# A change to a kernel

A Trainium2 kernel in raw Bass. Each change is traced through the code before it is run; then its result is given, and at the end why.

## The inputs

From the reference program:

~~~python
D_MODEL = 1024
BATCH = 1
SEQ = 256
DEPTH = 2
DEC_BATCH = 1
DEC_SEQ = 1024
PAST_LEN = 512
GRID_W = 64
MLA_HEADS = 4
QK_NOPE = 128
QK_ROPE = 64
V_HEAD = 128
Q_RANK = 256
KV_RANK = 128
MLA_WIDTH = MLA_HEADS * V_HEAD
CONV_GROUPS = 4
CONV_WIDTH = 256
CONV_K = 3
CMLP_GROUPS = 4
CMLP_WIDTH = 256
CHUNK = 128
MIX_WIDTH = MLA_WIDTH + CONV_WIDTH + CMLP_WIDTH
IN_WIDTH = Q_RANK + KV_RANK + QK_ROPE + 3 * CONV_WIDTH + 2 * CMLP_WIDTH
N_EXPERTS = 16
EC_FACTOR = 2
EXPERT_FF = D_MODEL // 2
ROPE_BASE = 10000.0
EPS = 1e-6
Q_BLOCK = 128
kernel_name = "hybrid_mla_conv_gmlp_ec_diffusion_step"
_drawn_inputs = setup_inputs
def setup_inputs(seed: int = 0) -> dict:
    key = jax.random.key(seed)
    ks = jax.random.split(key, 26)
    f32 = jnp.float32
    def nrm(k, shape, scale):
        return jax.random.normal(k, shape, f32) * scale
    return {
        "x_prompt": nrm(ks[0], (BATCH, SEQ, D_MODEL), 1.0),
        "x_sample": nrm(ks[1], (DEC_BATCH, DEC_SEQ, D_MODEL), 1.0),
        "cache_ckv": nrm(ks[2], (DEC_BATCH, DEPTH, PAST_LEN, KV_RANK), 1.0),
        "cache_krope": nrm(ks[3], (DEC_BATCH, DEPTH, PAST_LEN, QK_ROPE), 1.0),
        "c": nrm(ks[4], (DEC_BATCH, D_MODEL), 1.0),
        "c_ctx": nrm(ks[5], (D_MODEL,), 1.0),
        "w_ada": nrm(ks[6], (DEPTH, D_MODEL, 6 * D_MODEL), 0.5 * D_MODEL ** -0.5),
        "b_ada": nrm(ks[7], (DEPTH, 6 * D_MODEL), 0.02),
        "norm1_g": 1.0 + nrm(ks[8], (DEPTH, D_MODEL), 0.05),
        "norm2_g": 1.0 + nrm(ks[9], (DEPTH, D_MODEL), 0.05),
        "w_in": nrm(ks[10], (DEPTH, D_MODEL, IN_WIDTH), D_MODEL ** -0.5),
        "q_norm_g": 1.0 + nrm(ks[11], (DEPTH, Q_RANK), 0.05),
        "kv_norm_g": 1.0 + nrm(ks[12], (DEPTH, KV_RANK), 0.05),
        "w_uq": nrm(ks[13], (DEPTH, Q_RANK, MLA_HEADS * (QK_NOPE + QK_ROPE)), Q_RANK ** -0.5),
        "w_ukv": nrm(ks[14], (DEPTH, KV_RANK, MLA_HEADS * (QK_NOPE + V_HEAD)), KV_RANK ** -0.5),
        "conv_w": nrm(ks[15], (DEPTH, CONV_K, CONV_WIDTH), CONV_K ** -0.5),
        "spatial_w": nrm(ks[16], (DEPTH, CMLP_GROUPS, CHUNK, CHUNK), CHUNK ** -0.5),
        "spatial_b": 1.0 + nrm(ks[17], (DEPTH, CMLP_GROUPS, CHUNK), 0.1),
        "w_out": nrm(ks[18], (DEPTH, MIX_WIDTH, D_MODEL), MIX_WIDTH ** -0.5),
        "w_router": nrm(ks[19], (DEPTH, D_MODEL, N_EXPERTS), D_MODEL ** -0.5),
        "w_gate": nrm(ks[20], (DEPTH, N_EXPERTS, D_MODEL, EXPERT_FF), D_MODEL ** -0.5),
        "w_up": nrm(ks[21], (DEPTH, N_EXPERTS, D_MODEL, EXPERT_FF), D_MODEL ** -0.5),
        "w_down": nrm(ks[22], (DEPTH, N_EXPERTS, EXPERT_FF, D_MODEL), EXPERT_FF ** -0.5),
        "final_norm_g": 1.0 + nrm(ks[23], (D_MODEL,), 0.05),
    }
def setup_inputs(seed=0):
    import zlib
    import numpy as np
    out = dict(_drawn_inputs(seed))
    spreads = {}
    factors = {'cache_ckv': 7.129, 'cache_krope': 8.0, 'norm2_g': 3.54, 'q_norm_g': 8.0}
    for name, (base, spread) in spreads.items():
        noise = np.random.default_rng([zlib.crc32(name.encode()), seed]).standard_normal(out[name].shape)
        drawn = base * np.exp(spread * noise) if base else spread * noise
        out[name] = __import__('jax').numpy.asarray(drawn.astype(out[name].dtype))
    for name, factor in factors.items():
        out[name] = (out[name] * factor).astype(out[name].dtype)
    return out
~~~

## The kernel

This version passes the check below. Parts that the changes do not touch are left out, as marked.

~~~python
from contextlib import ExitStack
import numpy as np
import concourse.bass as bass
from concourse import mybir
F32 = mybir.dt.float32
U32 = mybir.dt.uint32
ALU = mybir.AluOpType
ACT = mybir.ActivationFunctionType
AX = mybir.AxisListType.X
P = 128
DEPTH, D = 2, 1024
NP, NS, PAST = 256, 1024, 512
T = NP + NS
NT = T // P
PT = NP // P
KD = D // P
HEADS, NOPE, ROPE, VH = 4, 128, 64, 128
QR, KVR = 256, 128
E, FF = 16, 512
CAP_P, CAP_S = 2 * NP // E, 2 * NS // E
SLOTS = CAP_P + CAP_S
EPS = 1e-6
SCALE = float(NOPE + ROPE) ** -0.5
# ... lines 24 to 30 left out
SLOT_DMAS = [19, 22, 18]
# ... lines 32 to 36 left out
NI = len(ITEMS)
# ... lines 38 to 44 left out
ROUNDS = ROUND_AT[-1]
# ... lines 46 to 58 left out
class Steps:
    def __init__(self, eng, sem):
        self.eng, self.sem, self.n = eng, sem, 0
    def done(self, ins):
        ins.then_inc(self.sem, 1)
        self.n += 1
        self.eng.wait_ge(self.sem, self.n)
# ... lines 66 to 74 left out
def backbone(nc, x_prompt, x_sample, cache_ckv, cache_krope, c, c_ctx, w_ada, b_ada, norm1_g, norm2_g, w_in,
             q_norm_g, kv_norm_g, w_uq, w_ukv, conv_w, spatial_w, spatial_b, w_out, w_router, w_gate, w_up,
             w_down, final_norm_g, rope_cos, rope_sin, rope_cos_t, rope_sin_t, y_prompt, y_sample, new_ckv, new_krope):
    x_dram = nc.dram_tensor("x_dram", (T, D), F32, kind="Internal").ap()
# ... lines 79 to 81 left out
    with ExitStack() as ctx:
        def sb(name, shape, dt=F32):
            return ctx.enter_context(nc.sbuf_tensor(name, shape, dt))
        def sem(name):
            return ctx.enter_context(nc.semaphore(name))
        ring = sb("ring", [P, 3, 4096])
        r1 = sb("r1", [P, 10240])
# ... lines 89 to 103 left out
        ss_act = sb("ss_act", [P, NT])
        eps = sb("eps", [P, 1])
# ... lines 106 to 109 left out
        stat = sb("stat", [P, 8])
# ... lines 111 to 123 left out
        gate_s = sb("gate_s", [P, E])
        gate_p = sb("gate_p", [P, E])
        idx_s = sb("idx_s", [P, E], U32)
        idx_g = sb("idx_g", [P, E + 2], U32)
        idx_q = sb("idx_q", [P, 4], U32)
        idx_p = sb("idx_p", [P, E], U32)
        jcol = sb("jcol", [P, 1])
        gcol = sb("gcol", [P, 1], U32)
        scol = sb("scol", [P, 2], U32)
# ... lines 133 to 135 left out
        PS = ctx.enter_context(nc.psum_tensor("PS", [P, 8, 512], F32))
        def psum(bank, n, rows=P):
            return PS[0:rows, bank, 0:n]
        def psum_wide(bank, n, rows=P):
            return PS[0:rows, :, :].rearrange("p b n -> p (b n)")[:, bank * 512:bank * 512 + n]
# ... lines 141 to 145 left out
        g1 = r1[:, 0:2048].rearrange("p (g d) -> p g d", g=2)
        g2s = r1[:, 2048:3072]
        g2p = r1[:, 3072:3328]
# ... lines 149 to 179 left out
        junk = mix[:, 0, 0:D]
# ... lines 181 to 191 left out
        XD = [r2[:, D * i:D * (i + 1)] for i in range(2)]
        XO = [r2[:, D * (2 + i):D * (3 + i)] for i in range(2)]
        junk_d = r2[:, 4096:5120]
        XN = [r2[:, D * (5 + i):D * (6 + i)] for i in range(2)]
        H2 = [r2[:, D * (7 + i):D * (8 + i)].rearrange("p (k t) -> p k t", k=KD) for i in range(2)]
        XS = r2[:, 0:D]
        XST = [r2[:, 2048 + 1280 * i:3328 + 1280 * i].rearrange("p (k s) -> p k s", k=KD) for i in range(2)]
        SG = r2[:, 4608:5248].rearrange("p (b s) -> p b s", b=4)
        HID = r2[:, 5248:5888].rearrange("p (b s) -> p b s", b=4)
        YES = r2[:, 6144:7168]
# ... lines 202 to 207 stand in the diff
        W_UQN = ring[:, 1, 0:1024].rearrange("p (k n) -> p k n", k=2)
        W_UQR = ring[:, 1, 1024:1536].rearrange("p (k n) -> p k n", k=2)
        W_UKV = ring[:, 1, 1536:2560]
        W_T = ring[:, 1, 2560:4096]
        W_OUT = [ring[:, LANDED[f"out{n}"][0], :].rearrange("p (k n) -> p k n", k=KD) for n in range(2)]
        W_G = ring[:, 0, :].rearrange("p (k n) -> p k n", k=KD)
        W_U = ring[:, 1, :].rearrange("p (k n) -> p k n", k=KD)
        W_D = ring[:, 2, :].rearrange("p (k n) -> p k n", k=4)
# ... lines 216 to 241 left out
        landed = [sem(f"unit_landed{i}") for i in range(3)]
# ... lines 243 to 321 left out
        xsp_copied = sem("xsp_copied")
        up_half = sem("up_half")
        down_p_summed = sem("down_p_summed")
        route_ready = sem("route_ready")
        gcol_ready = sem("gcol_ready")
        scol_ready = sem("scol_ready")
        xs_landed = sem("xs_landed")
        xs_turned = sem("xs_turned")
        xst_ready = sem("xst_ready")
        xst_ready2 = sem("xst_ready2")
        gate_summed = sem("gate_summed")
        silu_ready = sem("silu_ready")
        up_summed = sem("up_summed")
        hid_ready = sem("hid_ready")
        down_summed = sem("down_summed")
        ys_ready = sem("ys_ready")
        yp_ready = sem("yp_ready")
        yp_added = sem("yp_added")
        ye_added = sem("ye_added")
        dve_own = sem("dve_own")
        pool_waited = sem("pool_waited")
# ... lines 343 to 348 stand in the diff
        block = ctx.enter_context(nc.Block())
        def at(layer, per_layer, n):
            return layer * per_layer + n
        x_tiles = x_dram.rearrange("(t p) d -> t p d", p=P)
        xn_tiles = xn_dram.rearrange("(t p) d -> t p d", p=P)
        xnp_tiles = xnp_dram.rearrange("(t p) d -> t p d", p=P)
        x_quarters = x_dram.rearrange("t (j c) -> (t j) c", j=4)
# ... lines 356 to 365 left out
        def _(sp):
# ... lines 367 to 374 left out
            def unit(slot, *pairs):
                for dst, src in pairs:
                    sp.dma_start(dst, src).then_inc(landed[slot], 16)
            def rows_done(l):
                sp.wait_ge(xs_landed, (l + 1) * 16 * (E + 2))
                sp.wait_ge(xst_ready, at(l, E + 1, E + 1))
                sp.wait_ge(xst_ready2, at(l, E + 1, E + 1))
                sp.wait_ge(xsp_copied, at(l, E + 1, E + 1))
            for l in range(DEPTH):
# ... lines 384 to 390 left out
                sp.wait_ge(gate_summed, l * E + 1)
# ... lines 392 to 394 left out
                sp.wait_ge(up_summed, l * E + 1)
                unit(1, (W_IN[1], w_in_src[l, :, :, 1216:1728]))
                sp.wait_ge(down_summed, l * E + 1)
# ... lines 398 to 401 left out
                else:
                    sp.wait_ge(yp_added, at(l, 16 * E, 16))
# ... lines 404 to 406 left out
                if l:
                    sp.wait_ge(ye_added, at(l, 16 * E, 16))
# ... lines 409 to 448 left out
                    sp.dma_start(xnp_tiles[tile] if tile < PT else xn_tiles[tile - PT], XN[t % 2])\
                        .then_inc(xn_stored[t % 2], 16)
                sp.wait_ge(out_summed, at(l, NT, NT))
                with sp.Fori(0, E) as e:
                    sp.wait_ge(gate_summed, l * E + e + 1)
                    unit(0, (W_G, w_g_src[l, e]))
                    sp.wait_ge(up_summed, l * E + e + 1)
# ... lines 456 to 472 stand in the diff
            pool.memset(ada_b0, 0.0).then_inc(ada_zeroed, 1)
            pool.memset(ident[:, :], 0.0).then_inc(flip_zero, 1)
            pool.wait_ge(flip_zero, 1)
            pool.affine_select(out=ident[:, :], in_=ident[:, :], compare_op=ALU.not_equal, fill=1.0, base=0,
                               pattern=[[-1, P]], channel_multiplier=1).then_inc(ident_ready, 1)
            pool.memset(ones[:, :], 1.0).then_inc(ident_ready, 1)
            pool.memset(eps[:, :], EPS).then_inc(ident_ready, 1)
            pool.memset(idx_g[:, :], 0).then_inc(ident_ready, 1)
# ... lines 481 to 494 left out
            for j in range(4):
                pool.dma_start(ada_b0[32 * j:32 * j + 2, :].rearrange("p (n c) -> p n c", n=4),
                               ada_bsrc[0, j:j + 1, 0:4, :].to_broadcast([2, 4, P])).then_inc(ada0_bias, 16)
            for l in range(DEPTH):
                for dst, src in ((vec_rows[0:8, l, :], norm1_g[l].rearrange("(k p) -> k p", p=P)),
# ... lines 500 to 504 left out
                    pool.dma_start(dst, src).then_inc(vec_landed, 16)
            for signal, l in ((yp_added, 0), (ye_added, 1)):
                pool.dma_start(gkv_all[:, l, :], kv_norm_g[l][None, :].to_broadcast([P, KVR])).then_inc(signal, 16)
            for l in range(DEPTH):
                pool.dma_start(w_r_all[:, l, :, :], w_router[l].rearrange("(k p) e -> p k e", p=P)).then_inc(wr_landed, 16)
            def stand_alone():
                pool.sem_inc(pool_waited, 1)
            for l in range(DEPTH):
                pool.wait_ge(yp_added, at(l, 16 * E, 16))
                pool.wait_ge(ye_added, at(l, 16 * E, 16))
                for dst, src in ((raw_ckv, cache_ckv[0, l].rearrange("(t p) d -> p t d", p=P)),
                                 (raw_kr[:, :, 0:ROPE], cache_krope[0, l].rearrange("(t p) d -> p t d", p=P)),
                                 (raw_kr[:, :, ROPE:P], cache_krope[0, l].rearrange("(t p) d -> p t d", p=P))):
                    pool.dma_start(dst, src).then_inc(cache_landed, 16)
# ... lines 519 to 539 left out
                pool.dma_start(g2s, mod_dram[l, 1:2, 5 * D:6 * D].to_broadcast([P, D])).then_inc(g_landed, 16)
                for j in range(4):
                    pool.dma_start(g2p[32 * j:32 * j + 32, :],
                                   mod_dram[l, 0:1, 5 * D + 256 * j:5 * D + 256 * (j + 1)].to_broadcast([32, 256]))\
# ... lines 544 to 548 left out
                for q in range(4):
                    pool.indirect_dma_start(XQ[q], None, xnp_dram, bass.IndirectOffsetOnAxis(idx_q[:, q:q + 1], 0))\
                        .then_inc(xq_landed[q], 16)
                def first_gather(e):
                    pool.indirect_dma_start(XS, None, xn_dram, bass.IndirectOffsetOnAxis(idx_g[:, e:e + 1], 0))\
                        .then_inc(xs_landed, 16)
                def gather(e):
                    pool.tensor_copy(gcol[:, :], idx_g[:, bass.ds(e, 1)]).then_inc(gcol_ready, 1)
                    pool.wait_ge(gcol_ready, l * E + e - 1)
                    stand_alone()
                    pool.indirect_dma_start(XS, None, xn_dram, bass.IndirectOffsetOnAxis(gcol[:, :], 0))\
                        .then_inc(xs_landed, 16)
                def add_prompt_slots(e, par):
                    pool.tensor_copy(XST[par][:, :, CAP_S:SLOTS], XSP[:, :, bass.ds(e * CAP_P, CAP_P)])\
                        .then_inc(xsp_copied, 1)
                pool.wait_ge(route_ready, at(l, 1, 1))
                first_gather(0)
                pool.wait_ge(xsp_ready, at(l, 4, 4))
# ... lines 567 to 599 stand in the diff
            for signal in (gate_summed, up_summed, down_summed):
                pe.sem_inc(signal, 1)
            pe.wait_ge(ident_ready, 7)
            pe.wait_ge(c_landed, 32)
            pe.transpose(psum(7, 16), c_rows[:, :], ident[0:16, 0:16]).then_inc(c_turned, 1)
            pe.wait_ge(c_ready, 1)
            pe.wait_ge(cond_ready, 1)
            for n in range(ADA_FIRST):
# ... lines 608 to 614 left out
                if n == 1:
                    pe.wait_ge(vec_landed, 96 * DEPTH)
                    for l in range(DEPTH):
# ... lines 618 to 624 left out
            def unit_landed(l, name):
                slot, n = LANDED[name]
                pe.wait_ge(landed[slot], l * (16 * SLOT_DMAS[slot]) + 16 * n)
            for l in range(DEPTH):
# ... lines 629 to 698 left out
                for b, (name, u, c0) in enumerate(CONV_BLOCKS):
# ... lines 700 to 723 left out
                    else:
                        for r in ((0, 1) if b == 4 else (2, 3, 4)):
# ... lines 726 to 734 left out
                            if r >= 2:
# ... lines 736 to 738 left out
                                for j in range(4):
                                    m = 4 * (r - 2) + j
                                    src = W_UQN[:, m % 2, (m // 2) * P:(m // 2 + 1) * P] if m < 8 else \
# ... lines 742 to 855 left out
                def turn_out(n):
# ... lines 857 to 860 left out
                    done = turned(n + 1, 1, 0) - 1 if n + 1 < NI else ROUNDS
                    pe.wait_ge(pt_ready, at(l, ROUNDS, done))
# ... lines 863 to 986 left out
                def turn_affinity(t):
# ... lines 988 to 991 left out
                    src = aff_tok_p[:, tile, :] if tile < PT else aff_tok_s[:, tile - 6, :]
                    pe.transpose(PS[0:3 * E if tile < PT else 2 * E, 7, P:2 * P], src, ident[:, :]).then_inc(aff_turned, 1)
# ... lines 994 to 1052 left out
                pe.transpose(PS[:, 0, 0:2 * E], top_v[0:2 * E, CAP_P:SLOTS], ident[0:2 * E, 0:2 * E])
                pe.transpose(PS[:, 0, 2 * E:4 * E], top_f[0:2 * E, CAP_P:SLOTS], ident[0:2 * E, 0:2 * E]).then_inc(top_turned, 1)
                pe.wait_ge(lists_ready, at(l, 1, 1))
                pe.matmul(PS[:, 1, 0:2 * E], flip[:, :], lists[:, :, E:2 * E], start=True, stop=True)\
                    .then_inc(flip_summed, 1)
                turn_prompt_rows(3)
                pe.wait_ge(xsp_ready, at(l, 4, 4))
                pe.wait_ge(route_ready, at(l, 1, 1))
                def turn_rows(n):
                    pe.wait_ge(xs_landed, l * (16 * (E + 2)) + n * 16 + 16)
                    for k in range(KD):
                        ins = pe.transpose(PS[:, 6 + k // 4, (k % 4) * P:(k % 4 + 1) * P], XS[:, k * P:(k + 1) * P],
# ... lines 1065 to 1108 stand in the diff
            act.activation(c_t[:, :], psum(7, 16), ACT.Silu).then_inc(c_ready, 1)
            own = Steps(act, act_own)
            act.wait_ge(ident_ready, 7)
            def fetch_root():
                own.done(act.activation(stat[:, 0:1], eps[:, :], ACT.Sqrt))
            fetch_root()
            for l in range(DEPTH):
                mod_t, vec_t = mod_all[:, l, :], vec_all[:, l, :]
                scale1, scale2 = scale1_all[:, l, :, :], scale2_all[:, l, :, :]
                def root_mean_square(dst, src, scratch, t):
                    own.done(act.activation(scratch, src, ACT.Square, accum_out=ss_act[:, t:t + 1]))
                    return act.activation(dst, ss_act[:, t:t + 1], ACT.Sqrt, bias=eps[:, :], scale=1.0 / D)
# ... lines 1121 to 1124 left out
                def modulate_x(t):
                    g = 0 if t < PT else 1
                    act.wait_ge(h_turned, at(l, NT, t + 1))
                    for k in range(KD // 2):
                        ins = act.activation(hT[:, k, t * P:(t + 1) * P], PS[:, 2 * (t % 2), k * P:(k + 1) * P],
                                             ACT.Identity, bias=mod_t[:, g * 48 + k:g * 48 + k + 1],
                                             scale=scale1[:, g, k:k + 1])
# ... lines 1132 to 1136 left out
                for t in range(NT):
# ... lines 1138 to 1142 left out
                    act.activation(junk_q, PS[:, 4 + t % 2, 0:QR], ACT.Square, scale=float(QR) ** -0.5,
                                   accum_out=ss_lat[:, t, 0:1])
                    own.done(act.activation(junk_kv, PS[:, 4 + t % 2, QR:QR + KVR], ACT.Square,
                                            scale=float(KVR) ** -0.5, accum_out=ss_lat[:, t, 1:2]))
                    act.activation(rms_lat[:, t, :], ss_lat[:, t, :], ACT.Sqrt, bias=eps[:, :])\
                        .then_inc(latstat_ready, 1)
                for t in range(NT):
                    act.wait_ge(uv_summed, at(l, NT, t + 1))
                    act.activation(UV[:, t, :], psum(t % 4, 512), ACT.Copy).then_inc(uv_copied, 1)
                    if t == 2:
                        act.wait_ge(sp_turned, at(l, 1, 1))
                        act.activation(WST, psum(6, 512), ACT.Copy).then_inc(sp_ready, 1)
                    if t == 3:
                        act.wait_ge(cache_turned, at(l, 1, 1))
                        act.activation(CKV[:, NP:NP + PAST], psum(7, 512), ACT.Copy).then_inc(cache_ready, 1)
# ... lines 1158 to 1164 left out
                for b in (0, 2):
                    act.wait_ge(conv_summed, at(l, NC, b + 1))
                    act.activation(Y[b // 2], psum_wide(0, T), ACT.Copy).then_inc(gc_copied, 1)
# ... lines 1168 to 1173 left out
                act.activation(W_T, psum_wide(0, 1536), ACT.Copy).then_inc(wt_ready, 1)
                def copy_rotary(p):
                    act.wait_ge(qp_summed, at(l, 2, p + 1))
                    act.activation(QP[:, p, :], psum_wide(3, T), ACT.Copy).then_inc(qp_copied, 1)
# ... lines 1178 to 1186 left out
                for h in range(HEADS):
                    act.wait_ge(qa_summed, at(l, HEADS, h + 1))
                    act.activation(QA[:, h, :], psum_wide(3 * (h % 2), T), ACT.Copy).then_inc(qa_ready, 1)
                def exponents(n, slot):
# ... lines 1191 to 1195 left out
                    if t is PROMPT_TILES:
                        for i in range(PT):
                            c = 2 * slot + i
                            ins = act.activation(Pr[slot][:, i * NP:(i + 1) * NP], psum(3 * slot + i, NP), ACT.Exp,
                                                 bias=nmax[:, c:c + 1], scale=SCALE, accum_out=psum_row[:, c:c + 1])
                    else:
                        ins = act.activation(Pr[slot], psum_wide(3 * slot, KEYS_S), ACT.Exp,
                                             bias=nmax[:, 2 * slot:2 * slot + 1], scale=SCALE,
                                             accum_out=psum_row[:, 2 * slot:2 * slot + 1])
# ... lines 1205 to 1242 left out
                def copy_parts(t):
# ... lines 1244 to 1248 left out
                    act.activation(parts_t[t % 2], psum(6, P), ACT.Copy).then_inc(parts_ready, 1)
                def exponents_of(t):
# ... lines 1251 to 1253 left out
                    act.activation(logit[:, t % 2, :], logit[:, t % 2, :], ACT.Exp, bias=nmax[:, t % 2:t % 2 + 1],
                                   accum_out=psum_row[:, t % 2:t % 2 + 1]).then_inc(lexp_ready, 1)
# ... lines 1256 to 1262 left out
                def modulate_prompt_rows(q):
                    act.wait_ge(xq_turned, at(l, 4, q + 1))
                    for k in range(KD):
                        ins = act.activation(XSP[:, k, q * P:(q + 1) * P], psum_wide(4 + 2 * (q % 2), D)[:, k * P:(k + 1) * P],
                                             ACT.Identity, bias=mod_t[:, 24 + k:25 + k], scale=scale2[:, 0, k:k + 1])
                    ins.then_inc(xsp_ready, 1)
                def mean_square(s):
                    act.wait_ge(xo_ready, at(l, NT, s + 1))
                    own.done(act.activation(junk_d, XO[s % 2], ACT.Square, accum_out=ss_act[:, s:s + 1]))
                def root(s):
                    act.activation(ss[:, s:s + 1], ss_act[:, s:s + 1], ACT.Sqrt, bias=eps[:, :], scale=1.0 / D)\
# ... lines 1274 to 1282 left out
                        mean_square(s)
                for q in range(4):
                    modulate_prompt_rows(q)
                def modulate_rows(n, par):
                    act.wait_ge(xs_turned, l * (E + 1) + n + 1)
                    for k in range(KD // 2):
                        ins = act.activation(XST[par][:, k, 0:CAP_S], PS[:, 6, k * P:(k + 1) * P], ACT.Identity,
# ... lines 1290 to 1310 stand in the diff
            dve.sem_inc(ys_ready, 1)
            dve.sem_inc(yp_ready, 1)
            for j in range(4):
                own.done(dve.memset(jcol[32 * j:32 * j + 32, :], float(j)))
            def step(ins):
                own.done(ins)
            step(dve.memset(aff_tok_p[:, :, :], 0.0))
            def first_scale(l):
                for g in range(2):
                    ins = dve.scalar_tensor_tensor(out=scale1_all[:, l, g, :], in0=mod_all[:, l, g * 48 + 8:g * 48 + 16],
                                                   scalar=1.0, in1=vec_all[:, l, 0:8], op0=ALU.add, op1=ALU.mult)
                ins.then_inc(mod_ready, 1)
            def second_scale(l):
                for g in range(2):
                    ins = dve.scalar_tensor_tensor(out=scale2_all[:, l, g, :], in0=mod_all[:, l, g * 48 + 32:g * 48 + 40],
                                                   scalar=1.0, in1=vec_all[:, l, 8:16], op0=ALU.add, op1=ALU.mult)
                ins.then_inc(mod_ready, 1)
            def condition(dst):
                step(dve.memset(dst, 0.0))
# ... lines 1330 to 1333 left out
            step(dve.tensor_copy(vec_all[:, :, :], PS[:, 6, 0:64].rearrange("p (l v) -> p l v", l=2)[:, :, 0:29]))
            def first_modulation():
                dve.wait_ge(ada_summed, 1)
                dve.wait_ge(ada0_bias, 64)
                dve.tensor_tensor(ada_s0, psum(5, 512), ada_b0, ALU.add).then_inc(ada_biased, 1)
# ... lines 1339 to 1345 left out
                dve.wait_ge(yp_added, 16)
                dve.wait_ge(ye_added, 16)
            for l in range(DEPTH):
                mod_t, vec_t = mod_all[:, l, :], vec_all[:, l, :]
                scale1, scale2 = scale1_all[:, l, :, :], scale2_all[:, l, :, :]
                def normalise_x(t):
                    dve.wait_ge(ss_ready, at(l, NT, t + 1))
                    step(dve.reciprocal(rstd[:, t:t + 1], ss[:, t:t + 1]))
                    dve.tensor_scalar(XT[t % 4], XT[t % 4], rstd[:, t:t + 1], None, ALU.mult).then_inc(xn_ready, 1)
# ... lines 1355 to 1414 left out
                for cg in range(2):
# ... lines 1416 to 1419 left out
                    dve.tensor_tensor(z, y, psum_wide(3, T), ALU.mult).then_inc(xc_used, 1)
# ... lines 1421 to 1435 left out
                for cg in range(2):
                    dve.wait_ge(conv_summed, at(l, NC, 5 + cg))
                    dve.tensor_tensor(mix[:, 4 + cg, :], Y[cg], psum_wide(3 * cg, T), ALU.mult).then_inc(gb_used, 1)
                def rotate(p):
# ... lines 1440 to 1445 left out
                    dve.tensor_tensor(x, x, SHUF, ALU.add).then_inc(qp_ready, 1)
                condition(cond)
                dve.wait_ge(wa_summed, at(l, 1, 1))
                dve.tensor_copy(W_A.rearrange("p h k c -> p (h k c)"), psum_wide(0, 1024)).then_inc(wa_ready, 1)
# ... lines 1450 to 1452 left out
                def row_max(n, slot):
# ... lines 1454 to 1464 left out
                    dve.tensor_scalar(nmax[:, c:c + m], pmax[:, c:c + m], -SCALE, None, ALU.mult).then_inc(max_ready, 1)
# ... lines 1466 to 1491 left out
                def copy_value_heads(m):
# ... lines 1493 to 1495 left out
                    dve.tensor_copy(mix[:, h, t0:t0 + tn], psum(m % 6, tn)).then_inc(uvh_copied[1], 1)
                def bias_modulation(i):
# ... lines 1498 to 1506 left out
                    dve.tensor_tensor(ada_s[i % 2], psum(6, P), ada_b[i % 2], ALU.add).then_inc(ada_biased, 1)
# ... lines 1508 to 1555 left out
                dve.wait_ge(wr_landed, 16 * DEPTH)
# ... lines 1557 to 1562 left out
                dve.tensor_copy(shift_row, PS[0:E, 6, 0:2][:, :, None].to_broadcast([E, 2, P])).then_inc(shift_ready, 1)
                def copy_sums(t):
# ... lines 1565 to 1567 left out
                    dve.tensor_copy(H2[t % 2][:, 4:8, :].rearrange("p k t -> p (k t)"), psum(5, 512)).then_inc(h2_ready, 1)
                def affinity(t):
# ... lines 1570 to 1574 left out
                    dve.scalar_tensor_tensor(out=logit[:, i, :], in0=PS[:, 7, 0:E], scalar=rstd[:, t:t + 1],
                                             in1=const_row[:, g, :], op0=ALU.mult, op1=ALU.add).then_inc(logit_ready, 1)
                    dve.wait_ge(logit_ready, at(l, NT, t + 1))
                    step(dve.tensor_reduce(pmax[:, i:i + 1], logit[:, i, :], AX, ALU.max))
                    dve.tensor_scalar(nmax[:, i:i + 1], pmax[:, i:i + 1], -1.0, None, ALU.mult).then_inc(lmax_ready, 1)
# ... lines 1580 to 1583 left out
                    dve.tensor_scalar(out, logit[:, i, :], pinv[:, i:i + 1], None, ALU.mult).then_inc(aff_ready, 1)
                def add_residual(s):
# ... lines 1586 to 1592 left out
                    dve.tensor_tensor(XO[s % 2], XO[s % 2], XD[s % 2], ALU.add).then_inc(xo_ready, 1)
                def normalise_sums(s):
# ... lines 1595 to 1598 left out
                    dve.tensor_scalar(XN[s % 2], XO[s % 2], rstd[:, s:s + 1], None, ALU.mult).then_inc(xn2_ready, 1)
# ... lines 1600 to 1639 left out
                dve.tensor_scalar(idx_p[:, :], PS[:, 7, 16:16 + E], 4.0, jcol[:, :], ALU.mult, ALU.add)
                dve.tensor_copy(gate_p[:, :], PS[:, 7, 32:32 + E]).then_inc(ptab_ready, 1)
                rounds(PROMPT_ROUND + 5, 16, 2 * E)
                dve.tensor_scalar(top_f[0:2 * E, CAP_P:SLOTS], top_i[0:2 * E, CAP_P:SLOTS], half_base[:, :], None, ALU.add)\
# ... lines 1644 to 1648 left out
                dve.tensor_tensor(gate_s[:, :], lists[:, 0, 0:E], PS[:, 1, 0:E], ALU.max)
                dve.tensor_tensor(merge[:, 0, :], lists[:, 0, 0:E], PS[:, 1, 0:E], ALU.is_ge)
                step(dve.tensor_tensor(merge[:, 1, :], lists[:, 1, 0:E], PS[:, 1, E:2 * E], ALU.subtract))
                step(dve.tensor_tensor(merge[:, 1, :], merge[:, 1, :], merge[:, 0, :], ALU.mult))
                step(dve.tensor_tensor(merge[:, 1, :], merge[:, 1, :], PS[:, 1, E:2 * E], ALU.add))
                dve.tensor_copy(idx_g[:, 0:E], merge[:, 1, :])
                dve.tensor_scalar(idx_s[:, :], merge[:, 1, :], float(NP), None, ALU.add).then_inc(route_ready, 1)
                dve.wait_ge(route_ready, at(l, 1, 1))
                def modulate_rows(n, par):
                    dve.wait_ge(xs_turned, l * (E + 1) + n + 1)
                    for k in range(KD // 2, KD):
# ... lines 1660 to 1694 stand in the diff
_OUTS = [((1, NP, D), "float32"), ((1, NS, D), "float32"), ((1, DEPTH, NP, KVR), "float32"),
         ((1, DEPTH, NP, ROPE), "float32")]
def kernel(**inputs):
    import concourse.bacc as _bacc
    from concourse.bass_utils import run_bass_kernel_spmd as _run
    nc = _bacc.Bacc("TRN2", target_bir_lowering=False, num_devices=1)
    arrays, args = {}, []
# ... lines 1702 to 1714 left out
~~~

## The check

Each version is built for the chip and then run in the instruction-level simulator with its race detector on. The run must end, and the outputs must be finite and agree with the reference within bounds. A version can fail by a data race, a semaphore race, a deadlock, NaN or inf, wrong values, a read of memory that it has not written, or a refusal by the build. The simulator fills memory that was never written with NaN and refuses most reads of bytes that still belong to an earlier tile.

## Change 1, to the kernel above

~~~diff
--- before.py
+++ after.py
@@ -202,6 +202,8 @@
         YEP = r2[:, 7168:7424]
         XSP = r1[:, 3328:3328 + KD * 544].rearrange("p (k s) -> p k s", k=KD)
         XQ = [r1[:, 7680:8704], r1[:, 8704:9728], lat[:, 3584:4608], lat[:, 4608:5632]]
+        junk_f = r1[:, 7680:8704]
+        x_last = y_sample[0]
         XF = [mix_flat[:, D * t:D * (t + 1)] for t in range(NT)]
         W_IN = [ring[:, LANDED[f"in{u}"][0], 0:KD * w].rearrange("p (k n) -> p k n", k=KD)
                 for u, (_, w) in enumerate(W_IN_UNITS)]
@@ -343,6 +345,7 @@
         act_own = sem("act_own")
         fg_landed = sem("fg_landed")
         fx_landed = [sem(f"fx_landed{i}") for i in range(NT // 2)]
+        rows_added = sem("rows_added")
         fss_ready = sem("fss_ready")
         fy_ready = sem("fy_ready")
         fy_stored = sem("fy_stored")
@@ -456,17 +459,23 @@
                     unit(1, (W_U, w_u_src[l, e]))
                     sp.wait_ge(down_summed, l * E + e + 1)
                     unit(2, (W_D, w_d_src[l, e]))
-            sp.dma_start(g1[:, 0, :], final_norm_g[None, :].to_broadcast([P, D])).then_inc(fg_landed, 16)
-            sp.wait_ge(yp_added, 16 * E * DEPTH + 16)
-            for t in range(0, NT, 2):
-                if t == PT:
-                    sp.wait_ge(ye_added, 16 * E * DEPTH + 16)
+            def load_final(t):
                 sp.dma_start(mix_flat[:, D * t:D * (t + 2)].rearrange("p (t d) -> p t d", t=2),
                              x_dram[t * P:(t + 2) * P, :].rearrange("(t p) d -> p t d", p=P)).then_inc(fx_landed[t // 2], 16)
-            for t in range(NT):
-                sp.wait_ge(fy_ready, t + 1)
+            def store_final(t, n):
+                sp.wait_ge(fy_ready, n)
                 out = y_prompt[0, t * P:(t + 1) * P, :] if t < PT else y_sample[0, (t - PT) * P:(t - PT + 1) * P, :]
                 sp.dma_start(out, XF[t]).then_inc(fy_stored, 16)
+            sp.dma_start(g1[:, 0, :], final_norm_g[None, :].to_broadcast([P, D])).then_inc(fg_landed, 16)
+            sp.wait_ge(ye_added, at(DEPTH, 16 * E, 0))
+            for t in range(PT, NT, 2):
+                load_final(t)
+            for t in range(PT, NT):
+                store_final(t, t - PT + 1)
+            sp.wait_ge(yp_added, 16 * E * DEPTH + 16)
+            load_final(0)
+            for t in range(PT):
+                store_final(t, NT - PT + t + 1)
             sp.wait_ge(fy_stored, 16 * NT)
         @block.gpsimd
         def _(pool):
@@ -567,33 +576,54 @@
                 add_prompt_slots(0, 0)
                 pool.wait_ge(xs_turned, l * (E + 1) + 1)
                 first_gather(1)
-                with pool.Fori(0, E // 2) as ee:
+                def add_rows(e):
+                    pool.wait_ge(yp_added, l * (16 * E) + e * 16 + 16)
+                    pool.wait_ge(ye_added, l * (16 * E) + e * 16 + 16)
+                    stand_alone()
+                    pool.tensor_copy(scol[:, 0:1], idx_s[:, bass.ds(e, 1)])
+                    pool.tensor_copy(scol[:, 1:2], idx_p[:, bass.ds(e, 1)]).then_inc(scol_ready, 1)
+                    pool.wait_ge(scol_ready, l * E + e + 1)
+                    pool.wait_ge(yp_ready, l * E + e + 2)
+                    stand_alone()
+                    pool.indirect_dma_start(x_quarters, bass.IndirectOffsetOnAxis(scol[:, 1:2], 0), YEP, None,
+                                            compute_op=ALU.add).then_inc(yp_added, 16)
+                    pool.wait_ge(ys_ready, l * E + e + 2)
+                    stand_alone()
+                    pool.indirect_dma_start(x_dram, bass.IndirectOffsetOnAxis(scol[:, 0:1], 0), YES, None,
+                                            compute_op=ALU.add).then_inc(ye_added, 16)
+                with pool.Fori(0, E // 2 - (l == DEPTH - 1)) as ee:
                     for par in range(2):
                         e = ee * 2 + par
                         pool.wait_ge(xs_turned, l * (E + 1) + e + 2)
                         stand_alone()
                         add_prompt_slots(e + 1, 1 - par)
                         gather(e + 2)
-                        pool.wait_ge(yp_added, l * (16 * E) + e * 16 + 16)
-                        pool.wait_ge(ye_added, l * (16 * E) + e * 16 + 16)
-                        stand_alone()
-                        pool.tensor_copy(scol[:, 0:1], idx_s[:, bass.ds(e, 1)])
-                        pool.tensor_copy(scol[:, 1:2], idx_p[:, bass.ds(e, 1)]).then_inc(scol_ready, 1)
-                        pool.wait_ge(scol_ready, l * E + e + 1)
-                        pool.wait_ge(yp_ready, l * E + e + 2)
-                        stand_alone()
-                        pool.indirect_dma_start(x_quarters, bass.IndirectOffsetOnAxis(scol[:, 1:2], 0), YEP, None,
-                                                compute_op=ALU.add).then_inc(yp_added, 16)
-                        pool.wait_ge(ys_ready, l * E + e + 2)
-                        stand_alone()
-                        pool.indirect_dma_start(x_dram, bass.IndirectOffsetOnAxis(scol[:, 0:1], 0), YES, None,
-                                                compute_op=ALU.add).then_inc(ye_added, 16)
+                        add_rows(e)
+                if l == DEPTH - 1:
+                    pool.wait_ge(xs_turned, at(l, E + 1, E))
+                    stand_alone()
+                    add_prompt_slots(E - 1, 1)
+                    add_rows(E - 2)
+                    pool.wait_ge(yp_added, at(l, 16 * E, 16 * E))
+                    pool.wait_ge(ye_added, at(l, 16 * E, 16 * E))
+                    stand_alone()
+                    pool.indirect_dma_start(XS, None, x_dram, bass.IndirectOffsetOnAxis(idx_s[:, E - 1:E], 0))\
+                        .then_inc(xs_landed, 16)
+                    pool.wait_ge(yp_ready, at(l, E, E + 1))
+                    pool.indirect_dma_start(x_quarters, bass.IndirectOffsetOnAxis(idx_p[:, E - 1:E], 0), YEP, None,
+                                            compute_op=ALU.add).then_inc(yp_added, 16)
+                    pool.wait_ge(fy_stored, 16 * (NT - PT))
+                    pool.wait_ge(ys_ready, at(l, E, E + 1))
+                    pool.indirect_dma_start(x_last, bass.IndirectOffsetOnAxis(idx_g[:, E - 1:E], 0), YES, None)\
+                        .then_inc(ye_added, 16)
+                    pool.wait_ge(xs_landed, at(l, 16 * (E + 2), 16 * (E + 1)))
                 pool.wait_ge(yp_added, l * (16 * E) + 16 * E + 16)
                 pool.wait_ge(ye_added, l * (16 * E) + 16 * E + 16)
-                pool.wait_ge(xs_landed, (l + 1) * 16 * (E + 2))
-                pool.wait_ge(xst_ready, at(l, E + 1, E + 1))
-                pool.wait_ge(xst_ready2, at(l, E + 1, E + 1))
-                pool.wait_ge(xsp_copied, at(l, E + 1, E + 1))
+                if l < DEPTH - 1:
+                    pool.wait_ge(xs_landed, (l + 1) * 16 * (E + 2))
+                    pool.wait_ge(xst_ready, at(l, E + 1, E + 1))
+                    pool.wait_ge(xst_ready2, at(l, E + 1, E + 1))
+                    pool.wait_ge(xsp_copied, at(l, E + 1, E + 1))
             pool.wait_ge(ctx_stored, 32 * DEPTH)
         @block.tensor
         def _(pe):
@@ -1065,44 +1095,51 @@
                                            ident[:, :])
                     ins.then_inc(xs_turned, 1)
                 turn_rows(0)
-                with pe.Fori(0, E // 2) as ee:
+                def expert(e, par, last=False):
+                    pe.wait_ge(xst_ready, l * (E + 1) + e + 1)
+                    pe.wait_ge(xst_ready2, l * (E + 1) + e + 1)
+                    pe.wait_ge(xsp_copied, l * (E + 1) + e + 1)
+                    pe.wait_ge(yp_ready, l * E + e + 1)
+                    pe.wait_ge(landed[0], l * (16 * SLOT_DMAS[0]) + e * 16 + 64)
+                    for b in range(4):
+                        for k in range(KD):
+                            ins = pe.matmul(PS[:, b // 2, (b % 2) * 256:(b % 2) * 256 + SLOTS],
+                                            W_G[:, k, b * P:(b + 1) * P], XST[par][:, k, :], start=(k == 0),
+                                            stop=(k == KD - 1))
+                    ins.then_inc(gate_summed, 1)
+                    pe.wait_ge(landed[1], l * (16 * SLOT_DMAS[1]) + e * 16 + 112)
+                    for b in range(4):
+                        for k in range(KD):
+                            ins = pe.matmul(PS[:, 2 + b // 2, (b % 2) * 256:(b % 2) * 256 + SLOTS],
+                                            W_U[:, k, b * P:(b + 1) * P], XST[par][:, k, :], start=(k == 0),
+                                            stop=(k == KD - 1))
+                        if b == 1:
+                            ins.then_inc(up_half, 1)
+                    ins.then_inc(up_summed, 1)
+                    if not last:
+                        turn_rows(e + 1)
+                    pe.wait_ge(landed[2], l * (16 * SLOT_DMAS[2]) + e * 16 + 48)
+                    for k in range(4):
+                        if k % 2 == 0:
+                            pe.wait_ge(hid_ready, l * (2 * E) + e * 2 + 1 + k // 2)
+                        for j in range(4):
+                            ins = pe.matmul(PS[32 * j:32 * j + 32, 0, 0:256], HID[:, k, CAP_S:SLOTS],
+                                            W_D[:, k, 256 * j:256 * (j + 1)], start=(k == 0), stop=(k == 3))
+                    ins.then_inc(down_p_summed, 1)
+                    pe.wait_ge(ys_ready, l * E + e + 1)
+                    for n in range(2):
+                        for k in range(4):
+                            ins = pe.matmul(psum(4 + n, 512), HID[:, k, 0:CAP_S], W_D[:, k, n * 512:(n + 1) * 512],
+                                            start=(k == 0), stop=(k == 3))
+                        if last or n:
+                            ins.then_inc(down_summed, 1)
+                final = l == DEPTH - 1
+                with pe.Fori(0, E // 2 - final) as ee:
                     for par in range(2):
-                        e = ee * 2 + par
-                        pe.wait_ge(xst_ready, l * (E + 1) + e + 1)
-                        pe.wait_ge(xst_ready2, l * (E + 1) + e + 1)
-                        pe.wait_ge(xsp_copied, l * (E + 1) + e + 1)
-                        pe.wait_ge(yp_ready, l * E + e + 1)
-                        pe.wait_ge(landed[0], l * (16 * SLOT_DMAS[0]) + e * 16 + 64)
-                        for b in range(4):
-                            for k in range(KD):
-                                ins = pe.matmul(PS[:, b // 2, (b % 2) * 256:(b % 2) * 256 + SLOTS],
-                                                W_G[:, k, b * P:(b + 1) * P], XST[par][:, k, :], start=(k == 0),
-                                                stop=(k == KD - 1))
-                        ins.then_inc(gate_summed, 1)
-                        pe.wait_ge(landed[1], l * (16 * SLOT_DMAS[1]) + e * 16 + 112)
-                        for b in range(4):
-                            for k in range(KD):
-                                ins = pe.matmul(PS[:, 2 + b // 2, (b % 2) * 256:(b % 2) * 256 + SLOTS],
-                                                W_U[:, k, b * P:(b + 1) * P], XST[par][:, k, :], start=(k == 0),
-                                                stop=(k == KD - 1))
-                            if b == 1:
-                                ins.then_inc(up_half, 1)
-                        ins.then_inc(up_summed, 1)
-                        turn_rows(e + 1)
-                        pe.wait_ge(landed[2], l * (16 * SLOT_DMAS[2]) + e * 16 + 48)
-                        for k in range(4):
-                            if k % 2 == 0:
-                                pe.wait_ge(hid_ready, l * (2 * E) + e * 2 + 1 + k // 2)
-                            for j in range(4):
-                                ins = pe.matmul(PS[32 * j:32 * j + 32, 0, 0:256], HID[:, k, CAP_S:SLOTS],
-                                                W_D[:, k, 256 * j:256 * (j + 1)], start=(k == 0), stop=(k == 3))
-                        ins.then_inc(down_p_summed, 1)
-                        pe.wait_ge(ys_ready, l * E + e + 1)
-                        for n in range(2):
-                            for k in range(4):
-                                ins = pe.matmul(psum(4 + n, 512), HID[:, k, 0:CAP_S], W_D[:, k, n * 512:(n + 1) * 512],
-                                                start=(k == 0), stop=(k == 3))
-                        ins.then_inc(down_summed, 1)
+                        expert(ee * 2 + par, par)
+                if final:
+                    expert(E - 2, 0)
+                    expert(E - 1, 1, last=True)
         @block.scalar
         def _(act):
             act.wait_ge(c_turned, 1)
@@ -1290,21 +1327,38 @@
                                              bias=mod_t[:, 72 + k:73 + k], scale=scale2[:, 1, k:k + 1])
                     ins.then_inc(xst_ready, 1)
                 modulate_rows(0, 0)
-                with act.Fori(0, E // 2) as ee:
+                def expert(e, par, last=False):
+                    act.wait_ge(gate_summed, l * E + e + 2)
+                    for b in range(2):
+                        src = PS[:, b, :].rearrange("p (b s) -> p b s", b=2)[:, :, 0:SLOTS]
+                        ins = act.activation(SG[:, 2 * b:2 * b + 2, :], src, ACT.Silu)
+                    ins.then_inc(silu_ready, 1)
+                    if not last:
+                        modulate_rows(e + 1, 1 - par)
+                final = l == DEPTH - 1
+                with act.Fori(0, E // 2 - final) as ee:
                     for par in range(2):
-                        e = ee * 2 + par
-                        act.wait_ge(gate_summed, l * E + e + 2)
-                        for b in range(2):
-                            src = PS[:, b, :].rearrange("p (b s) -> p b s", b=2)[:, :, 0:SLOTS]
-                            ins = act.activation(SG[:, 2 * b:2 * b + 2, :], src, ACT.Silu)
-                        ins.then_inc(silu_ready, 1)
-                        modulate_rows(e + 1, 1 - par)
-                fetch_root()
-            for t in range(NT):
+                        expert(ee * 2 + par, par)
+                if final:
+                    expert(E - 2, 0)
+                    expert(E - 1, 1, last=True)
+                else:
+                    fetch_root()
+            def final_root(t):
                 act.wait_ge(fx_landed[t // 2], 16)
-                own.done(act.activation(junk_d, XF[t], ACT.Square, accum_out=ss_act[:, t:t + 1]))
+                own.done(act.activation(junk_f, XF[t], ACT.Square, accum_out=ss_act[:, t:t + 1]))
                 act.activation(ss[:, t:t + 1], ss_act[:, t:t + 1], ACT.Sqrt, bias=eps[:, :], scale=1.0 / D)\
                     .then_inc(fss_ready, 1)
+            for t in range(PT, NT):
+                final_root(t)
+            act.wait_ge(rows_added, 1)
+            own.done(act.activation(junk_f[:, 0:512], YES[:, 0:512], ACT.Square, accum_out=stat[:, 1:2]))
+            own.done(act.activation(stat[:, 2:3], stat[:, 1:2], ACT.Identity, bias=eps[:, :], scale=1.0 / D))
+            act.wait_ge(rows_added, 2)
+            own.done(act.activation(junk_f[:, 512:1024], YES[:, 512:1024], ACT.Square, accum_out=stat[:, 3:4]))
+            act.activation(stat[:, 4:5], stat[:, 3:4], ACT.Sqrt, bias=stat[:, 2:3], scale=1.0 / D).then_inc(fss_ready, 1)
+            for t in range(PT):
+                final_root(t)
         @block.vector
         def _(dve):
             own = Steps(dve, dve_own)
@@ -1660,35 +1714,68 @@
                         ins = dve.tensor_scalar(XST[par][:, k, 0:CAP_S], PS[:, 7, (k - 4) * P:(k - 3) * P],
                                                 scale2[:, 1, k:k + 1], mod_t[:, 72 + k:73 + k], ALU.mult, ALU.add)
                     ins.then_inc(xst_ready2, 1)
+                def hidden(e, b):
+                    if b == 0:
+                        dve.wait_ge(silu_ready, l * E + e + 1)
+                        dve.wait_ge(up_half, l * E + e + 1)
+                    else:
+                        dve.wait_ge(up_summed, l * E + e + 2)
+                    src = PS[:, 2 + b, :].rearrange("p (b s) -> p b s", b=2)[:, :, 0:SLOTS]
+                    dve.tensor_tensor(HID[:, 2 * b:2 * b + 2, :], SG[:, 2 * b:2 * b + 2, :], src, ALU.mult)\
+                        .then_inc(hid_ready, 1)
+                def weigh_prompt(e):
+                    dve.wait_ge(down_p_summed, l * E + e + 1)
+                    dve.wait_ge(yp_added, l * (16 * E) + e * 16 + 16)
+                    dve.scalar_tensor_tensor(out=YEP, in0=PS[:, 0, 0:256], scalar=gate_p[:, bass.ds(e, 1)], in1=g2p,
+                                             op0=ALU.mult, op1=ALU.mult).then_inc(yp_ready, 1)
+                def expert(e, par):
+                    hidden(e, 0)
+                    hidden(e, 1)
+                    modulate_rows(e + 1, 1 - par)
+                    weigh_prompt(e)
+                    dve.wait_ge(down_summed, l * E + e + 2)
+                    dve.wait_ge(ye_added, l * (16 * E) + e * 16 + 16)
+                    dve.scalar_tensor_tensor(out=YES, in0=psum_wide(4, D), scalar=gate_s[:, bass.ds(e, 1)], in1=g2s,
+                                             op0=ALU.mult, op1=ALU.mult).then_inc(ys_ready, 1)
                 modulate_rows(0, 0)
-                with dve.Fori(0, E // 2) as ee:
+                final = l == DEPTH - 1
+                with dve.Fori(0, E // 2 - final) as ee:
                     for par in range(2):
-                        e = ee * 2 + par
-                        dve.wait_ge(silu_ready, l * E + e + 1)
-                        for b in range(2):
-                            if b == 0:
-                                dve.wait_ge(up_half, l * E + e + 1)
-                            else:
-                                dve.wait_ge(up_summed, l * E + e + 2)
-                            src = PS[:, 2 + b, :].rearrange("p (b s) -> p b s", b=2)[:, :, 0:SLOTS]
-                            dve.tensor_tensor(HID[:, 2 * b:2 * b + 2, :], SG[:, 2 * b:2 * b + 2, :], src,
-                                              ALU.mult).then_inc(hid_ready, 1)
-                        modulate_rows(e + 1, 1 - par)
-                        dve.wait_ge(down_p_summed, l * E + e + 1)
-                        dve.wait_ge(yp_added, l * (16 * E) + e * 16 + 16)
-                        dve.scalar_tensor_tensor(out=YEP, in0=PS[:, 0, 0:256], scalar=gate_p[:, bass.ds(e, 1)], in1=g2p,
-                                                 op0=ALU.mult, op1=ALU.mult).then_inc(yp_ready, 1)
-                        dve.wait_ge(down_summed, l * E + e + 2)
-                        dve.wait_ge(ye_added, l * (16 * E) + e * 16 + 16)
-                        dve.scalar_tensor_tensor(out=YES, in0=psum_wide(4, D), scalar=gate_s[:, bass.ds(e, 1)], in1=g2s,
-                                                 op0=ALU.mult, op1=ALU.mult).then_inc(ys_ready, 1)
-            dve.wait_ge(fg_landed, 16)
-            for t in range(NT):
-                dve.wait_ge(fss_ready, t + 1)
+                        expert(ee * 2 + par, par)
+                if final:
+                    expert(E - 2, 0)
+            def final_norm(t, n):
+                dve.wait_ge(fss_ready, n)
                 step(dve.reciprocal(rstd[:, t:t + 1], ss[:, t:t + 1]))
                 dve.wait_ge(fx_landed[t // 2], 16)
                 dve.scalar_tensor_tensor(out=XF[t], in0=XF[t], scalar=rstd[:, t:t + 1], in1=g1[:, 0, :],
                                          op0=ALU.mult, op1=ALU.mult).then_inc(fy_ready, 1)
+            l = DEPTH - 1
+            hidden(E - 1, 0)
+            dve.wait_ge(fg_landed, 16)
+            final_norm(PT, 1)
+            hidden(E - 1, 1)
+            final_norm(PT + 1, 2)
+            final_norm(PT + 2, 3)
+            weigh_prompt(E - 1)
+            for t in range(PT + 3, NT):
+                final_norm(t, t - PT + 1)
+            dve.wait_ge(ye_added, at(l, 16 * E, 16 * E))
+            for n in range(2):
+                c = slice(512 * n, 512 * (n + 1))
+                dve.wait_ge(down_summed, at(l, E, E + 1 + n))
+                step(dve.scalar_tensor_tensor(out=YES[:, c], in0=psum(4 + n, 512), scalar=gate_s[:, E - 1:E],
+                                              in1=g2s[:, c], op0=ALU.mult, op1=ALU.mult))
+                if n == 0:
+                    dve.wait_ge(xs_landed, at(l, 16 * (E + 2), 16 * (E + 1)))
+                dve.tensor_tensor(YES[:, c], YES[:, c], XS[:, c], ALU.add).then_inc(rows_added, 1)
+            dve.wait_ge(fss_ready, NT - PT + 1)
+            dve.wait_ge(rows_added, 2)
+            step(dve.reciprocal(stat[:, 5:6], stat[:, 4:5]))
+            dve.scalar_tensor_tensor(out=YES, in0=YES, scalar=stat[:, 5:6], in1=g1[:, 0, :], op0=ALU.mult,
+                                     op1=ALU.mult).then_inc(ys_ready, 1)
+            for t in range(PT):
+                final_norm(t, NT - PT + 2 + t)
 _INS = ["x_prompt", "x_sample", "cache_ckv", "cache_krope", "c", "c_ctx", "w_ada", "b_ada", "norm1_g", "norm2_g",
         "w_in", "q_norm_g", "kv_norm_g", "w_uq", "w_ukv", "conv_w", "spatial_w", "spatial_b", "w_out", "w_router",
         "w_gate", "w_up", "w_down", "final_norm_g"]
~~~

### Trace

1. Hunks in order.
- Views: `junk_f` is r1 7680:8704, `x_last` is `y_sample[0]`.
- Semaphore: `rows_added` is new.
- SP tail: sample tiles 2..9 load after `ye_added`, then store. Prompt tiles 0, 1 load after `yp_added`, then store. All ten stores raise `fy_stored`.
- Pool: `add_rows` is factored out. In layer 1 the loop makes 7 trips. Expert 14 follows, then a gather of x rows into XS, the last prompt add, a plain scatter of YES into y_sample, and four end waits limited to layer 0.
- PE: `expert` is factored out. The last expert skips `turn_rows` and raises `down_summed` twice.
- ACT: the last expert skips `modulate_rows`, the squares move to `junk_f`, and stat columns 1..4 are used.
- DVE: `hidden`, `weigh_prompt` and `final_norm` are factored out. Norms interleave with expert 15, YES is finished in halves, and stat column 5 is used.

2. Does SP load sample tiles too early? `ye_added` starts at 16 from the `gkv_all` load for layer 1. `at(DEPTH, 16 * E, 0)` is 512 = 16 + 16*31, so experts up to 14 of layer 1 have been added. The 32nd sample add is replaced by the scatter to y_sample, so sample rows of x_dram no longer change. Prompt adds index `x_quarters` through idx_p, which holds prompt rows. The load is sound.

3. Gathers in layer 1: `first_gather(0)` and `(1)`, then `gather(e + 2)` for e = 0..13, make 16. First trip: `gcol_ready` waits 16+1 = 17 and layer 0 left 16. Middle trip e=6: gather(8) waits 16+7 = 23, the seventh. Last trip e=13: gather(15) waits 30, the fourteenth. The extra XS gather is the 17th, so `xs_landed` reaches 288+272 = 560, which both Pool and DVE await.

4. Is XS overwritten while PE reads it? `pool.wait_ge(xs_turned, at(l, E + 1, E))` is 17+16 = 33: 17 from layer 0 plus `turn_rows` 0..15. It stands before the gather. The gathered x rows include experts 0..14, since `ye_added` 512 is awaited before it.

5. Prompt slots: `add_prompt_slots(E - 1, 1)` writes XST[1], last read by expert 13. `turn_rows(14)` and `turn_rows(15)` follow the up matmuls of experts 13 and 14 in PE order, and `xs_turned` 33 covers expert 13's reads. Counts: 1 + 14 + 1 = 16 in layer 1, and expert 15 waits 17+16 = 33. It closes.

6. PE counts. `down_summed` has one initial increment, so it is 32 after expert 14 of layer 1. Expert 15 raises it to 33 and 34, matching `at(l, E, E + 1 + n)` = 33, 34. SP's last wait on it is 32. While DVE reads bank 4, PE writes bank 5, which is a different bank. `ys_ready` for expert 15 is 16+15+1 = 32 = 1 + 31, met by `expert(E - 2, 0)`. The final YES raises it to 33, Pool's wait.

7. Deadlock? ACT runs silu 15, then the sample roots, which need the loads after expert 14's add. DVE runs `hidden(15, 0)`, norm 2, `hidden(15, 1)`, norms 3 and 4, `weigh_prompt(15)`, norms 5..9. ACT's sample roots do not wait on DVE norms, and PE's gate and up matmuls do not wait on them either. Pool's last prompt add needs `yp_ready` 33, the initial 1 plus 32 products. Pool's `fy_stored` wait needs only the eight sample norms and stores. No cycle appears.

8. `fss_ready`: sample roots give 1..8, the YES root 9, prompt roots 10 and 11. DVE waits `NT - PT + 1` = 9, then 10 and 11. `fy_ready`: sample 1..8, prompt 9 and 10, equal to SP's arguments. These agree.

9. Memory of the squares. XSP ends at 3328+4352 = 7680, where `junk_f` begins. It shares bytes with XQ[0], whose transposes precede `modulate_prompt_rows` on ACT through `xq_turned`. SG at r2 4608..5248 is no longer hit. Other aliases of r1 are in omitted lines.

10. Finish of YES. ACT reads half 0 after `rows_added` 1 while DVE writes half 1, so the bytes are disjoint. Stat column 2 holds ss0/D + eps and becomes the bias of the root over ss1/D, giving the full mean square plus EPS. `own.done` orders columns 1, 2 and 3. DVE waits `fss_ready` 9 before rescaling YES in place. Bias and scalar operands are [P,1] columns, and each VectorE instruction has at most one PSUM tensor. The operands are legal.

11. The scatter uses `idx_g`, local sample rows of y_sample, and carries already normalised full rows. It must follow the eight sample stores. The guarding line is `pool.wait_ge(fy_stored, 16 * (NT - PT))`, or 128. Each store adds 16, so can anything else reach this count? SP continues after issuing the eighth store without waiting on `fy_stored`. It waits `yp_added` 528, loads tiles 0 and 1, waits `fy_ready` 9 and issues a ninth store on the same semaphore.

12. Is the ninth store ordered after Pool's wait? Pool issues the last prompt add before waiting on `fy_stored`, so `yp_added` 528 does not imply that the wait passed. DVE's prompt norm needs `fx_landed[0]`, `fss_ready` 10 and its own earlier work on YES. ACT's prompt root needs `rows_added` 2 and the load. None needs `fy_stored` or the final scatter. The only SP wait on `fy_stored` is `16 * NT`, at the end.

13. Is the eighth store complete before the ninth starts, by queue order? The Trainium skill's DMA page says up to 16 engines finish independently and that with two DMAs in flight on one semaphore, early completions of the later fill the count of the earlier. Unless something orders the ninth store behind the eight, a total of 128 can therefore mix increments of store 9 with a sample store still missing some. The 128 wait is ambiguous in that case, and y_sample rows could then be written by scatter and store in either order. The suspicion stands. In practice the prompt loads and norms give the sample stores long to finish, so values would probably be right.

14. Do the other shared counters have this fault? Loads use `fx_landed` per pair. Within a layer each XS gather after the first follows a turned predecessor, and Pool awaits `xs_landed` 288 between the layers. `yp_added` and `ye_added` adds each await the previous one. The final `fy_stored` 160 is the whole total. That leaves in doubt only the 128 wait, a partial count with a later increment.

15. Weighing: counts, banks, values and progress close. The likely fault is the `fy_stored` wait that stores 9 and 10 may also feed, a semaphore race that would be present in the ordering on every schedule; a data race on y_sample would be its consequence. The forecast is that the detector reports the semaphore. The doubt is whether it treats one queue's stores as completing in order.

Verdict before the run: it fails with a semaphore race (chance of passing: 27 in 100).

### Result

The version passed the check.

## Why change 1 passed

A near version failed with a data race:

~~~text
RaceCondition: Single-core race (core 0)
WRITE(scol) without proper synchronization with prior op READ(scol) that updates ye_added to 512, but this WRITE only waited on ye_added >= 496.
Prior Instruction I-931 :  PL DMACopy out=[dt.float32@x_dram_set:[[1024, 1280], [1, 1024]]] in=[dt.float32@r2_set+6144:[[9216, 128], [1, 1024]], dt.uint32@scol_set:[[2, 128], [1, 1]], R[Pool_last_index_929]] queue=qPoolDynamic mode=Copy oob_is_err=True cce_op=AluOpType.add single_packet=False ant_dge_precooked=False  update:S[ye_added]+=16
Current Instruction I-932 :  PL TensorCopy out=[dt.uint32@scol_set:[[2, 128], [1, 1]]] in=[dt.uint32@idx_s_set+15:[[16, 128], [1, 1]]] 
~~~

From that version to this one:

~~~diff
--- before.py
+++ after.py
@@ -605,14 +605,11 @@
                     add_prompt_slots(E - 1, 1)
                     add_rows(E - 2)
-                    pool.tensor_copy(scol[:, 0:1], idx_s[:, E - 1:E])
-                    pool.tensor_copy(scol[:, 1:2], idx_p[:, E - 1:E]).then_inc(scol_ready, 1)
-                    pool.wait_ge(scol_ready, at(l, E, E))
                     pool.wait_ge(yp_added, at(l, 16 * E, 16 * E))
                     pool.wait_ge(ye_added, at(l, 16 * E, 16 * E))
                     stand_alone()
-                    pool.indirect_dma_start(XS, None, x_dram, bass.IndirectOffsetOnAxis(scol[:, 0:1], 0))\
+                    pool.indirect_dma_start(XS, None, x_dram, bass.IndirectOffsetOnAxis(idx_s[:, E - 1:E], 0))\
                         .then_inc(xs_landed, 16)
                     pool.wait_ge(yp_ready, at(l, E, E + 1))
-                    pool.indirect_dma_start(x_quarters, bass.IndirectOffsetOnAxis(scol[:, 1:2], 0), YEP, None,
+                    pool.indirect_dma_start(x_quarters, bass.IndirectOffsetOnAxis(idx_p[:, E - 1:E], 0), YEP, None,
                                             compute_op=ALU.add).then_inc(yp_added, 16)
                     pool.wait_ge(fy_stored, 16 * (NT - PT))
~~~

The easiest place to break was the handover from expert 14 to the separately written last expert. `add_rows(E - 2)` ends with an indirect add whose DMA still reads `scol[:, 0:1]` after issue. Inside it, the two copies into scol follow waits for `ye_added` and `yp_added`. For expert 14 in layer 1 the first is 16·16 + 14·16 + 16 = 496.

The near version copied `idx_s[:, E - 1:E]` into scol directly after `add_rows(E - 2)`, before `pool.wait_ge(ye_added, at(l, 16 * E, 16 * E))`, which is 512. The message names that pair: DMACopy I-931 reads scol and raises `ye_added` to 512; TensorCopy I-932 writes scol having waited only for 496. The rule comes from the message: the completion of the DMA must be awaited before its offset column is rewritten.

The passing version has no such write. Its last gather and prompt add take `idx_s[:, E - 1:E]` and `idx_p[:, E - 1:E]`. The index tables are filled before `route_ready`, which Pool awaits, and no printed line rewrites them afterwards. In the rolled loop, the waits at the head of `add_rows` protect the same copies.

The final scatter follows `pool.wait_ge(fy_stored, 16 * (NT - PT))`, 128, which the checker accepted.

The trace in hindsight. Steps 13 and 15 made the forecast: "The 128 wait is ambiguous", then a race "on every schedule". The rule of the DMA page was applied without asking what stands between the eight stores and the ninth: SP loads tiles 0 and 1 behind the eight stores, DVE waits for `fx_landed[0]`, and SP waits `fy_ready` 9 before the ninth store. All ten stores come from SP in one order, and likely the completion of that load, which uses the same 16 engines, shows the eight stores landed, though no message says so. The skill page says that completion is not FIFO and that a later DMA can fill an earlier count, but also that each engine's increment lands after its earlier writes. The printed lines put no wait between the ninth store and Pool's wait, and by this order none is needed; a chip was not run.

No step visited scol. Step 4 checked XS for the added gather but not its offset operand, `IndirectOffsetOnAxis(idx_s[:, E - 1:E], 0)`. Comparing 496 with 512 would have shown why it bypasses scol. The semaphore totals recounted (560, 33, 512, 528) hold.

To carry over. When the last trip of a loop with indirect DMAs is peeled off, check the offset column as well as the data: a scratch column may be rewritten only once the DMA that reads it is known to have completed. Judge a partial count on a shared DMA semaphore by whether the later DMA is issued only after the wait, or after the counted ones are known to have landed.
